# A change to a kernel

A Trainium2 kernel in raw Bass. Each change is traced through the code before it is run; then its result is given, and at the end why.

## The inputs

From the reference program:

~~~python
D_MODEL = 1024
BATCH = 1
SEQ = 512
DEPTH = 2
N_A_LAYERS = DEPTH // 2
N_B_LAYERS = DEPTH - N_A_LAYERS
CONV_WIDTH = 31
N_HEADS = 16
HEAD_DIM = D_MODEL // N_HEADS
D_FF = 4 * D_MODEL
D_PLE = 256
Q_BLOCK = 128
EPS = 1e-6
NEG_BIG = -1e30
DEPTH_2 = 1
LRU_WIDTH = 512
LRU_HEADS = 8
LRU_HEAD_DIM = LRU_WIDTH // LRU_HEADS
LRU_CONV = 4
LRU_C = 8.0
MOBA_HEADS = 8
MOBA_HEAD_DIM = 64
MOBA_WIDTH = MOBA_HEADS * MOBA_HEAD_DIM
MOBA_BLOCK = 256
MOBA_TOPK = 3
MOBA_Q_CHUNK = 16
MEM_LEN = 256
XATTN_HEADS = 4
XATTN_HEAD_DIM = 128
XATTN_WIDTH = XATTN_HEADS * XATTN_HEAD_DIM
N_BRANCH = 3
IN_COLS = 2 * LRU_WIDTH + 3 * MOBA_WIDTH + XATTN_WIDTH + N_BRANCH * D_MODEL
D_FF_2 = 3 * D_MODEL
FFN_CONV = 3
NORM_EPS = 1e-6
_drawn_inputs = setup_inputs
def setup_inputs(seed=0):
    out = dict(first_inputs(seed))
    for name, value in second_inputs(seed + 1).items():
        if name != "x":
            out[name + "_2"] = value
    return out
def setup_inputs(seed=0):
    import zlib
    import numpy as np
    out = dict(_drawn_inputs(seed))
    spreads = {}
    factors = {'mix_norm': 2.74,
     'conv_b_pw1': 5.219,
     'conv_b_dw': 2.767,
     'conv_ln_b': 5.596,
     'kv_norm': 4.45,
     'ple_norm': 8.0,
     'mix_norm_gain_2': 3.655,
     'lru_b_a_2': 29.157,
     'lru_b_x_2': 8.0,
     'mem_norm_gain_2': 8.0,
     'ffn_norm_gain_2': 10.471,
     'ffn_conv_b_2': 29.439,
     'final_norm_gain_2': 22.872,
     'lru_conv_b_2': 3.156}
    for name, (base, spread) in spreads.items():
        noise = np.random.default_rng([zlib.crc32(name.encode()), seed]).standard_normal(out[name].shape)
        drawn = base * np.exp(spread * noise) if base else spread * noise
        out[name] = __import__('jax').numpy.asarray(drawn.astype(out[name].dtype))
    for name, factor in factors.items():
        out[name] = (out[name] * factor).astype(out[name].dtype)
    return out
~~~

## The kernel

This version passes the check below. Parts that the changes do not touch are left out, as marked.

~~~python
from contextlib import ExitStack
import concourse.bass as bass
from concourse import mybir
F32 = mybir.dt.float32
F32R = mybir.dt.float32r
BF16 = mybir.dt.bfloat16
ALU = mybir.AluOpType
ACT = mybir.ActivationFunctionType
AX = mybir.AxisListType
P = 128
S = 512
D = 1024
KB = D // P
QB = S // P
SLAB = 16 * P
PART = SLAB // 2
RING = 4
AHEAD = RING - 1
TAPS = 31
POOL_TAPS = (9, 7, 7, 5)
PE_TAPS = (0, 0, 0, 5)
POOL_LEAD, CONV_LEAD = (4, 0, 0, 0), (11, 0, 0, 0)
EPS = 1e-6
MEM = 256
# ... lines 25 to 31 stand in the diff
PARAM_BLOCKS = [
    ("mix0", 8), ("mix1", 8), ("b_a1", 8), ("b_g1", 8), ("w_dw", 8 * TAPS), ("b_dw", 8), ("ln_g", 8), ("ln_b", 8),
    ("b_pw2", 8), ("kv", 8), ("ffn0", 8), ("ffn1", 8), ("ple0", 8), ("ple1", 8), ("final1", 8),
    ("mix2", 8), ("lru_w", 16), ("lru_b", 4), ("lru_ba", 4), ("lru_bx", 4), ("lam", 4), ("memg", 8),
# ... lines 36 to 42 left out
class Pos:
    def __init__(self, const, step=0, i=0):
        self.const, self.step, self.i = const, step, i
    def at(self, d=0):
        return self.const + d + self.step * self.i
    def slot(self, ring, d=0):
        return (self.const + d) % ring
    def turns(self, ring, d=0):
        assert self.step % ring == 0
        return (self.const + d) // ring + (self.step // ring) * self.i
    def plus(self, d):
        return Pos(self.const + d, self.step, self.i)
# ... lines 55 to 68 left out
def build(nc, hbm, out):
    led = Ledger()
    rows_of, freed_at, slab_at = [], [], []
    def phase(slabs=0, blks=0, rows=8, src=0, tiles=4, **more):
        at = {"slab": led.take("slab", slabs), "blk": led.take("blk", blks)}
# ... lines 74 to 76 left out
        for s, r in enumerate(of):
            b += 8 // r if r else tiles * (1 - s % 2)
# ... lines 79 to 90 left out
    memkv = phase(slabs=8, blks=8, rows=[8] * 4 + [0] * 4, src=8, tiles=2)
    ln = phase(split=8)
    pw2 = phase(slabs=8, src=12, blks=8, split=8, sq=8, acc=7, norm=1, stat=1)
# ... lines 94 to 100 left out
    gq = phase(slabs=8, blks=8, src=53)
# ... lines 102 to 125 left out
    with ExitStack() as ctx:
        def sb(name, shape, dt=F32, where=ctx):
            return where.enter_context(nc.sbuf_tensor(name, shape, dt))
        def sem(name):
            return ctx.enter_context(nc.semaphore(name))
# ... lines 131 to 140 left out
        inv_d = sb("inv_d", [P, P])
        ident, identb, tri = sb("ident", [P, P]), sb("identb", [P, P], BF16), sb("tri", [P, P], BF16)
        T = sb("T", [P, 4, S])
        U = sb("U", [P, 2, S])
        acc_sq, sqb = sb("acc_sq", [P, S]), sb("sqb", [P, 2, S])
# ... lines 146 to 149 left out
        rcol, colv = sb("rcol", [P, QB]), sb("colv", [P, QB])
        nmax, rsum, rinv = sb("nmax", [P, STATS]), sb("rsum", [P, STATS]), sb("rinv", [P, STATS])
        sp = sb("sp", [P, 8, 4])
        fin_gain, colv2 = sb("fin_gain", [P, KB]), sb("colv2", [P, QB])
        root, zeros = sb("root", [P, 2, QB]), sb("zeros", [P, QB])
# ... lines 155 to 160 left out
        with ExitStack() as lb:
            v_s, qT = sb("v_s", [P, QB, D], F32, lb), sb("qT", [P, KB, S], F32, lb)
# ... lines 163 to 169 left out
        with ExitStack() as lc:
# ... lines 171 to 178 left out
            with ExitStack() as c3:
                qm, vm = sb("qm", [P, 4, S], F32, c3), sb("vm", [P, QB, HALF], F32, c3)
# ... lines 181 to 184 left out
        km = mkv[:, :].rearrange("p (c s) -> p c s", c=4)
        big = u_pad[:, :, TAPS - 1:]
        bigs, proj_sb = (big, big1), kT
# ... lines 188 to 194 stand in the diff
        mem_sq = mkv[:, :].rearrange("p (k s) -> p k s", k=KB)
        SP_OPS = 9 + len(ATANH)
        conv_w, pool_w, prod_w = [], [], []
# ... lines 198 to 203 left out
        def pe_diag(s, n):
            return T[:, 2 * s, n * P:n * P + P] if n < 4 else U[:, 1, s * P:s * P + P]
        def conv_end(i, s=1):
            return conv_w[i].end + s + 1
        gp = ctx.enter_context(nc.psum_tensor("gp", [P, 4, S], F32))
        ms = ctx.enter_context(nc.psum_tensor("ms", [P, 4, S], F32))
# ... lines 210 to 228 left out
        m_hi, m_lo, p_hi_done, p_lo_done = sem("mem_hi"), sem("mem_lo"), sem("p_hi_done"), sem("p_lo_done")
        proj_stored, proj_back = [sem(f"proj_stored{i}") for i in range(2)], sem("proj_back")
        tap_done, pool_conv = sem("tap_product"), sem("pool_conv")
# ... lines 232 to 239 stand in the diff
        f_stat, f_v, f_exp, f_stored, f_chain = (
            sem("f_stat"), sem("f_v"), sem("f_exp"), sem("f_stored"), sem("f_chain"))
        wf_split, wf_hi_done, silu_done = sem("wf_split"), sem("wf_hi_done"), sem("silu_done")
# ... lines 243 to 248 left out
        c_eps, c_inv, root_done, diag_a, diag_v, row_done = (
# ... lines 250 to 252 left out
        diag_done, pe_tap_done = sem("tap_diagonal"), sem("pe_taps")
# ... lines 254 to 257 left out
        out_ready, stored = sem("out_ready"), sem("stored")
# ... lines 259 to 274 left out
        def _(q):
            def slab(pos, first):
                s = pos.slot(2)
                if not first:
                    q.wait_ge(w_lo_done, Pos(2 * pos.const, 2 * pos.step, pos.i).at(-2))
                at = Pos(slab_at[2 * pos.const], pos.step, pos.i).at()
                q.dma_start(raw[:, s], hbm["w"][at] if isinstance(at, int)
                            else hbm["w"][bass.ds(at, 1)].rearrange("a p n -> p (a n)")
                            ).then_inc(raw_ready[s], 16)
            def slabs(a, b):
                while a < 2:
                    slab(Pos(a), True)
                    a += 1
                while b > a:
                    n = 1
                    while a + n < b and slab_at[2 * (a + n)] == slab_at[2 * a] + n:
                        n += 1
                    if n % 2 or n < 4:
                        slab(Pos(a), False)
                        a += 1
                        continue
                    with q.Fori(0, n // 2) as i:
                        slab(Pos(a, 2, i), False)
                        slab(Pos(a + 1, 2, i), False)
                    a += n
# ... lines 300 to 313 left out
            q.dma_start(big, proj_hbm[0]).then_inc(proj_back, 16)
# ... lines 315 to 319 left out
            q.dma_start(negc_hbm, T[0:16, 3]).then_inc(f_stored, 16)
# ... lines 321 to 336 left out
            for t, name in ((wga, "w_a"), (wgx, "w_x")):
                q.wait_ge(wg_zero, 2)
                for hh in range(2):
                    q.dma_start(t[64 * hh:64 * hh + 64, :, 64 * hh:64 * hh + 64],
# ... lines 341 to 353 stand in the diff
            g.memset(identb[:], 0.0).then_inc(const_ready, 1)
            g.memset(tri[:], 0.0).then_inc(const_ready, 1)
            g.memset(inv_d[:], 1.0 / D).then_inc(const_ready, 1)
# ... lines 357 to 364 left out
            def slab(pos):
                src, at = part(pos)
                g.wait_ge(w_hi_done, pos.at(1))
                g.tensor_tensor(at(w_lo), src, f32(at(w_hi)), ALU.subtract).then_inc(w_lo_done, 1)
            def slabs(a, b):
                while a < b:
                    n = 1
                    while a + RING * n <= b and rows_of[a:a + RING] * n == rows_of[a:a + RING * n]:
                        n += 1
                    n -= 1
                    if n > 1:
                        with g.Fori(0, n) as i:
                            for s in range(RING):
                                slab(Pos(a + s, RING, i))
                        a += RING * n
                    else:
                        slab(Pos(a))
                        a += 1
            def add_taps(i, after):
                for n, (s, t) in enumerate(pool_w[i].steps):
                    g.wait_ge(tap_done, prod_w[i].at(s, t + 1))
                    if t >= 1:
                        g.wait_ge(pool_conv, pool_w[i].at(s, t - 1))
                    g.tensor_tensor(pool_sum[:, s], pool_sum[:, s], sqb[:, s], ALU.add).then_inc(pool_conv, 1)
                    for a in after.get(n, ()):
                        slab(Pos(a))
# ... lines 391 to 394 left out
                slab(Pos(s))
            add_taps(0, {0: [6], 3: [7], 6: [8], 9: [9], 12: [10], 15: [11]})
            p_low(0)
# ... lines 398 to 408 stand in the diff
            slabs(gq["slab"] + AHEAD, gxg["slab"] + AHEAD)
            g.wait_ge(lo_done, xat["split"] + 4)
            g.memset(wga[:], 0.0).then_inc(wg_zero, 1)
            g.memset(wgx[:], 0.0).then_inc(wg_zero, 1)
            g.memset(xap[:, :, 0:3], 0.0).then_inc(pad_zero, 1)
            slabs(gxg["slab"] + AHEAD, br[1]["slab"])
# ... lines 415 to 429 left out
            for a in range(AHEAD):
# ... lines 431 to 433 left out
            slabs(br[1]["slab"] + AHEAD, ffn2["slab"])
# ... lines 435 to 446 left out
        def _(pe):
# ... lines 448 to 456 left out
            def slab_ws(sp_, bp, x, k0=0, kk=8, n=S, ready=None, hook=None):
                s = sp_.slot(RING)
                cc = 8 // kk
                pe.wait_ge(w_lo_done, sp_.at(1))
                for c in range(cc):
                    b = free_bank(bp, c)
                    for k in range(kk):
                        if ready is not None and c == 0:
                            pe.wait_ge(lo_done, ready.at(k + 1))
                        at = (k * cc + c) * P
                        m = three(gp[:, b, 0:n], w_hi[:, s, at:at + P], w_lo[:, s, at:at + P],
                                  x[0][:, k0 + k, 0:n], x[1][:, k0 + k, 0:n], k == 0, k == kk - 1)
# ... lines 469 to 477 stand in the diff
                        xh, xl = x[0][:, k, t * P:t * P + P], x[1][:, k, t * P:t * P + P]
                        wh, wl = w_hi[:, s, at:at + 256], w_lo[:, s, at:at + 256]
                        m = three(gp[:, b, 0:256], xh, xl, wh, wl, k == 0, k == 7)
                    m.then_inc(blk_done, 1)
            def gemm(at, x, n_slabs=8, hook=None, ready=None):
                a = 0
                if hook or ready is not None:
# ... lines 485 to 495 left out
            def first_blocks(at, x, ready, n=2, hook=None, hook_k=8):
                sp_, bp = Pos(at["slab"]), Pos(at["blk"])
                banks = [free_bank(bp, c) for c in range(n)]
                for k in range(8):
# ... lines 500 to 502 left out
                    for c in range(n):
                        if k == 0:
                            pe.wait_ge(w_lo_done, sp_.at(c + 1))
                        s = sp_.slot(RING, c)
# ... lines 507 to 515 left out
            def stat(at, src_ready):
                pe.wait_ge(acc_done, src_ready)
                pe.matmul(ms[:, 0, :], inv_d[:], acc_sq[:], start=True, stop=True).then_inc(stat_done, 1)
            def col_stats():
                for t in range(QB):
                    m = pe.matmul(ms[:, 1, t:t + 1], acc_sq[:, t * P:t * P + P], inv_d[:, 0:1],
                                  start=True, stop=True, skip_group_check=True)
                m.then_inc(col_stat, 1)
            pe.wait_ge(const_ready, 8)
            def memory_stat():
                pe.wait_ge(msq_done, 1)
                pe.wait_ge(u_done, 1)
                for k in range(8):
                    m = pe.matmul(ms[:, 1, 0:MEM], inv_d[:], mem_sq[:, k], start=(k == 0), stop=(k == 7))
                m.then_inc(mstat_done, 1)
            def memory_turn():
                pe.wait_ge(mrstd_done, 1)
                pe.wait_ge(conv_done, conv_end(2, 0))
                for t in range(2):
                    m = pe.matmul(ms[:, 0, t:t + 1], U[:, 0, t * P:t * P + P], inv_d[:, 0:1], start=True, stop=True, skip_group_check=True)
# ... lines 536 to 542 left out
            def columns(src, at, start=True, stop=True):
                for t in range(QB):
                    m = pe.matmul(at[:, t:t + 1], src[:, t * P:t * P + P], inv_d[:, 0:1], start=start, stop=stop, skip_group_check=True)
                return m
            def clear_columns(at):
                pe.matmul(at[:, 0:QB], inv_d[:], zeros[:], start=True, stop=False, skip_group_check=True)
# ... lines 549 to 558 stand in the diff
            def pe_taps(s):
                pe.wait_ge(u_done, 7 + s)
                pe.wait_ge(diag_done, PE_TAPS[3] * (s + 1))
                for n in range(PE_TAPS[3]):
                    m = pe.matmul(ms[:, 1 + s, :], pe_diag(s, n), u_of(6 + s, TAPS - PE_TAPS[3] + n), start=(n == 0),
                                  stop=(n == PE_TAPS[3] - 1))
                m.then_inc(pe_tap_done, 1)
            first_blocks(pw1[0], A, x0["split"], hook=x_columns, hook_k=7)
            spread(0, x_diag, ms[:, 3])
            pair(0, 2)
            memory_stat()
            pair(1)
            pair(2)
# ... lines 572 to 579 stand in the diff
            pe.wait_ge(m_lo, 1)
            for s in range(4):
                slab_ws(Pos(memkv["slab"] + s), Pos(memkv["blk"] + s), M, n=MEM)
            def mean(k):
                pe.wait_ge(conv_done, conv_end(k // 2, k % 2))
                return pe.matmul(ms[:, 0, :], inv_d[:], big[:, k], start=(k == 0), stop=(k == 7), skip_group_check=True)
            pe.wait_ge(mcol_done, 1)
# ... lines 587 to 602 stand in the diff
                f = ffn[l]
                src = pw2 if l == 0 else wo
                gemm(f, X, ready=src["split"], hook=lambda: stat(f, src["acc"] + 7))
# ... lines 606 to 614 left out
            def kv_stats():
                stat(gq, gate[0]["acc"] + 7)
                col_stats()
            first_blocks(gq, B, gate[0]["split"], hook=kv_stats)
            rest_of(gq, B, 2, 8)
# ... lines 620 to 625 left out
            with pe.Fori(0, 2) as i:
                for s in range(2):
                    slab_xs(Pos(gv["slab"] + 2 * s, 4, i), Pos(gv["blk"] + 4 * s, 8, i), A, 4)
            def head_attention(at, n, queries, keys, values, before):
                t0, N = at["step"], 4 * n
                def S_(i):
                    j, qb = i // 4, ROW_TILE[i % 4]
                    w, bank = (qb + 1) * P, (ms, gp)[i % 2]
# ... lines 634 to 638 left out
                    for hh in range(2):
                        r = slice(64 * hh, 64 * hh + 64)
                        pe.matmul(bank[:, hh, 0:w], queries[r, j, qb * P:qb * P + P], keys[r, j, 0:w], start=True, stop=False)
                    for hh in range(2):
                        pe.matmul(bank[:, hh, qb * P:w], identb[:], tri[:], start=False, stop=True).then_inc(scored, 1)
# ... lines 644 to 652 left out
                def V_(i):
# ... lines 654 to 657 left out
                    for kb in range(qb + 1):
                        for hh in range(2):
                            c = j * P + 64 * hh
                            m = pe.matmul(gp[64 * hh:64 * hh + 64, 2 + j % 2, qb * P:qb * P + P], values[:, kb, c:c + 64],
                                          probT[(2 * i + hh) % 4][:, kb * P:kb * P + P], start=(kb == 0), stop=(kb == qb),
                                          skip_group_check=True)
# ... lines 664 to 674 left out
            def c_stats():
                pe.wait_ge(acc_done, gate[1]["acc"] + 7)
                columns(acc_sq, ms[:, 1])
                pe.wait_ge(fin_acc, 7)
                columns(acc_fin, ms[:, 1, QB:]).then_inc(col_stat, 1)
            first_blocks(gqx, A, fin["split"], n=3, hook=c_stats, hook_k=6)
            spread(2, fin_diag, ms[:, 0])
            rest_of(gqx, A, 3, 4)
            spread(3, var_diag, ms[:, 2])
            def memory_attention():
# ... lines 685 to 700 left out
                def V_(i):
# ... lines 702 to 707 left out
                    for kb in range(2):
                        m = pe.matmul(gp[:, 2 + j % 2, t * P:t * P + P], mv[:, kb, j * P:j * P + P],
                                      probT[i % 4][:, kb * P:kb * P + P], start=(kb == 0), stop=(kb == 1), skip_group_check=True)
# ... lines 711 to 751 left out
            for s in range(2):
                slab_xs(Pos(gvm["slab"] + 2 * s), Pos(gvm["blk"] + 4 * s), A, 4)
# ... lines 754 to 767 left out
            clear_columns(ms[:, 1])
            pe.wait_ge(acc_done, f["acc"] + 6)
            columns(acc_sq, ms[:, 1], False, False)
            pe.wait_ge(sq_done, f["sq"] + 8)
            columns(sqb[:, 1], ms[:, 1], False, True).then_inc(stat_x, 1)
            spread(4, end_diag, ms[:, 0])
            spread(4, end_diag, ms[:, 2])
        @block.scalar
        def _(act):
            def next_w(pos):
                if not pos.step and pos.const + AHEAD >= NS:
                    return
                src, at = part(pos, AHEAD)
                s = pos.slot(RING, AHEAD)
                act.wait_ge(raw_ready[s // 2], 16 * (pos.turns(RING, AHEAD) + 1))
                if pos.const > 0:
                    b = freed_at[pos.const - 1]
                    act.wait_ge(blk_done, Pos(b, freed_at[pos.const - 1 + pos.step] - b, pos.i).at())
                act.activation(at(w_hi), src, ACT.Copy).then_inc(w_hi_done, 1)
            def next_of(at, s):
                next_w(Pos(at["slab"] + s))
            def square(c, at):
                if c >= 3:
                    act.wait_ge(acc_done, at["acc"] + c - 2)
                dst = acc_sq[:] if c == 0 else sqb[:, c % 2]
                act.activation(dst, h[:, c], ACT.Square).then_inc(sq_done, 1)
# ... lines 794 to 816 left out
            def diagonal(n, diag):
                act.wait_ge(root_done, n + 1)
                for t in range(2, QB):
                    act.activation(diag[:, t * P:t * P + P], ident[:], ACT.Copy, scale=root[:, n % 2, t:t + 1]).then_inc(diag_a, 1)
# ... lines 821 to 825 left out
            diagonal(0, x_diag)
            next_w(Pos(0))
            def memory_squares():
                act.wait_ge(mem_ready, 16)
                act.activation(mem_sq, mem_raw[:], ACT.Square).then_inc(msq_done, 1)
# ... lines 831 to 835 left out
            def sigmoid(i, s):
                wait_evac(act, Pos(pw1[i]["blk"]), 2 * s + 1)
                act.activation(T[:, 2 * s + 1], T[:, 2 * s + 1], ACT.Sigmoid, bias=col("b_g1", 2 * i + s)).then_inc(sg_done, 1)
            def tap_products(i, after, hooks):
                for n, (s, t) in enumerate(prod_w[i].steps):
# ... lines 841 to 847 left out
                    else:
                        if t >= 2:
                            act.wait_ge(pool_conv, pool_w[i].at(s, t - 2))
                        m = act.activation(sqb[:, s], src, ACT.Copy, scale=col("w_dw", 8 * t + c))
                    m.then_inc(tap_done, 1)
                    for a in after.get(n, ()):
                        next_w(Pos(a - AHEAD))
# ... lines 855 to 867 left out
            def diagonals(s):
                act.wait_ge(row_done, 1)
# ... lines 870 to 875 left out
            def memory_high():
                act.wait_ge(mscaled, 8)
                act.activation(M[0], mem_raw[:], ACT.Copy).then_inc(m_hi, 1)
            def memory_root():
                act.wait_ge(mvar_done, 1)
                act.activation(U[:, 0, 0:MEM], var[:, 0:MEM], ACT.Sqrt).then_inc(mrstd_done, 1)
            def memory_values(s):
                bp = Pos(memkv["blk"] + 4 + 2 * s)
                if not s:
                    act.wait_ge(mcol_done, 1)
                for t in range(2):
                    wait_blk(act, bp, t)
                    act.activation(mv[:, t, 256 * s:256 * s + 256], gp[:, bp.slot(4, t), 0:256], ACT.Copy, scale=mcol[:, t:t + 1]
                                   ).then_inc(evac[bp.slot(4, t)], 1)
            sigmoid(0, 0)
            next_w(Pos(1))
            next_w(Pos(2))
# ... lines 893 to 900 left out
            next_w(Pos(17 - AHEAD))
            p_high(1)
            tap_products(2, {2: [18], 4: [19], 6: [20], 9: [21], 11: [22]},
                         {1: lambda: diagonals(0), 3: lambda: diagonals(1), 5: lambda: sigmoid(3, 0), 10: lambda: sigmoid(3, 1),
# ... lines 905 to 917 stand in the diff
            for k in range(8):
                act.wait_ge(normed, k + 1)
                if k >= 2:
                    act.wait_ge(lo_done, ln["split"] + k - 1)
# ... lines 922 to 934 stand in the diff
                next_w(pos)
                act.wait_ge(full, fu.at(k + 1))
                act.activation(H_[0][:, k], U[:, k % 2], ACT.Copy).then_inc(hi_done, 1)
            def last_norm_parts(c):
# ... lines 939 to 942 left out
                dst = acc_fin[:] if c == 0 else U[:, c % 2]
                act.activation(dst, h[:, c], ACT.Square, scale=col("final1", c)).then_inc(fin_sq, 1)
                act.activation(a_hi[:, c], h[:, c], ACT.Copy, scale=fin_gain[:, c:c + 1]).then_inc(hi_done, 1)
            def ffn_layer(l, X, H_):
                f = ffn[l]
                fu = f["full"]
                for k in range(8):
                    if k == 0:
                        finish_norm(pw2 if l == 0 else wo)
                    up_hi(Pos(f["slab"] + k), Pos(fu), H_, k)
                with act.Fori(0, 3) as i:
                    for s in range(8):
                        next_w(Pos(f["slab"] + 8 + s, 16, i))
                    for k in range(8):
                        up_hi(Pos(f["slab"] + 16 + k, 16, i), Pos(fu + 8, 8, i), H_, k)
                for k in range(8):
                    next_of(f, 56 + k)
                    prep(k, X, "ple%d" % l, f, lambda: wait_evac(act, Pos(f["blk"] + 56), k))
                g = gate[l]
                for c in range(9):
                    if c < 8:
                        next_of(g, c)
# ... lines 965 to 967 left out
                        act.activation(ms[:, 2 + c % 2], T[:, c % 2], ACT.Sigmoid).then_inc(sg_done, 1)
# ... lines 969 to 977 left out
            for s in range(8):
                next_of(gq, s)
# ... lines 980 to 988 left out
            for s in range(8):
                next_of(gk, s)
                if s == 0:
                    act.wait_ge(f_v, 2)
                    act.activation(T[0:16, 2], T[0:16, 1], ACT.Exp, scale=-1.0).then_inc(f_exp, 1)
            for s in range(4):
                next_of(gv, 2 * s)
                next_of(gv, 2 * s + 1)
# ... lines 997 to 1027 left out
            next_of(gqx, 0)
            act.wait_ge(col_var, 2)
            root_of(2, colv2[:], 2.0 ** 20)
            diagonal(2, fin_diag)
            act.activation(rcol[:], colv2[:], ACT.Sqrt).then_inc(col_done, 1)
            root_of(3, colv[:], 2.0 ** 20)
            diagonal(3, var_diag)
            for s in range(1, 4):
                next_of(gqx, s)
            def memory_attention():
# ... lines 1038 to 1052 left out
                for i in range(N + 3):
# ... lines 1054 to 1059 left out
                    if i in (9, 13):
                        next_of(gxg, i // 4 - 2)
                H_(3)
            memory_attention()
            def branch(n):
                at = br[n]
                for half in range(2):
                    bp = Pos(at["blk"] + 8 * half)
                    for s in range(6):
                        next_of(at, 6 * half + s)
                        if s < 4:
                            wait_evac(act, bp, s)
                            act.activation(T[:, s], T[:, s], ACT.Sigmoid).then_inc(sg_done, 1)
            for s in range(2, 8):
                next_of(gxg, s)
# ... lines 1075 to 1094 left out
            def gate_sigmoid(half, s):
                wait_evac(act, Pos(br[2]["blk"] + 8 * half), s)
                act.activation(T[:, s], T[:, s], ACT.Sigmoid).then_inc(sg_done, 1)
            for half in range(2):
                for s in range(2):
                    next_of(br[2], 6 * half + s)
# ... lines 1101 to 1128 left out
            def gu(sp_, gl, fu, k):
# ... lines 1130 to 1136 left out
                act.activation(T[:, k % 2], T[:, k % 2], ACT.Gelu_apprx_tanh, bias=bias).then_inc(gelu_done, 1)
                act.wait_ge(full, fu.at(k + 1))
                act.activation(a_hi[:, k], U[:, k % 2], ACT.Copy).then_inc(hi_done, 1)
            for k in range(8):
                gu(Pos(f["slab"] + 2 * k), Pos(0), Pos(f["full"]), k)
            with act.Fori(0, 2) as i:
                for s in range(8):
                    next_w(Pos(f["slab"] + 16 + s, 24, i))
                for k in range(8):
                    gu(Pos(f["slab"] + 24 + 2 * k, 24, i), Pos(24, 24, i), Pos(f["full"] + 8, 8, i), k)
            for k in range(8):
                next_of(f, 64 + k)
# ... lines 1149 to 1155 left out
            diagonal(4, end_diag)
            act.wait_ge(row_done, 6)
            act.activation(rstd[:], ms[:, 2], ACT.Copy).then_inc(rows_copied, 1)
        @block.vector
        def _(v):
            def tt(o, a, b, op):
                return v.tensor_tensor(o, a, b, op)
            def stt(o, a, s, b, op0, op1):
                return v.scalar_tensor_tensor(o, a, s, b, op0, op1)
            def low(at, n, o, full_ap, hi):
                v.wait_ge(hi_done, at + n + 1)
                tt(o, full_ap, f32(hi), ALU.subtract).then_inc(lo_done, 1)
# ... lines 1168 to 1170 left out
            def add_square(at, k):
# ... lines 1172 to 1176 left out
                tt(acc_sq[:], acc_sq[:], sqb[:, k % 2], ALU.add).then_inc(acc_done, 1)
# ... lines 1178 to 1184 left out
            def norm(at):
# ... lines 1186 to 1188 left out
                v.tensor_scalar(var[:], ms[:, 0], EPS, None, ALU.add).then_inc(eps_done, 1)
                finish_var(at)
            def norm_col(n):
                v.wait_ge(col_stat, n + 1)
                v.tensor_scalar(colv[:], ms[:, 1, 0:QB], EPS, None, ALU.add).then_inc(col_eps, 1)
                v.wait_ge(col_eps, n + 1)
                v.reciprocal(colv[:], colv[:]).then_inc(col_var, 1)
            def scaled(o, bp, c):
                wait_blk(v, bp, c)
                b = bp.slot(4, c)
                tt(o, gp[:, b], rstd[:], ALU.mult).then_inc(evac[b], 1)
            v.wait_ge(par_ready, 16)
            tt(fin_gain[:], col("final1", 0, KB), col("mix2", 0, KB), ALU.mult).then_inc(fin_gain_done, 1)
            for s in range(2):
                src, at = part(Pos(s))
                v.wait_ge(w_hi_done, s + 1)
                tt(at(w_lo), src, f32(at(w_hi)), ALU.subtract).then_inc(w_lo_done, 1)
# ... lines 1206 to 1209 left out
            def inverse_column(n, src):
                v.tensor_scalar(colv[:], src, EPS, 2.0 ** -20, ALU.add, ALU.mult).then_inc(c_eps, 1)
                v.wait_ge(c_eps, n + 1)
                v.reciprocal(colv[:], colv[:]).then_inc(c_inv, 1)
            def diagonal(n, diag):
                v.wait_ge(root_done, n + 1)
                for t in range(2):
                    v.tensor_scalar(diag[:, t * P:t * P + P], ident[:], root[:, n % 2, t:t + 1], None, ALU.mult).then_inc(diag_v, 1)
            v.wait_ge(stat_x, 1)
            inverse_column(0, ms[:, 1, 0:QB])
            v.wait_ge(const_ready, 8)
            diagonal(0, x_diag)
            v.wait_ge(pad_zero, 1)
            def out_a(i, s):
# ... lines 1224 to 1226 left out
                tt(ms[:, 1 + s], gp[:, b], rstd[:], ALU.mult).then_inc(evac[b], 1)
            def out_g(i, s):
                scaled(T[:, 2 * s + 1], Pos(pw1[i]["blk"]), 2 * s + 1)
            def make_u(i, s):
# ... lines 1231 to 1233 left out
                stt(u_of(c, TAPS - 1), ms[:, 1 + s], col("b_a1", c), T[:, 2 * s + 1], ALU.add, ALU.mult).then_inc(u_done, 1)
            def tap(i, s, n):
                c, t = 2 * i + s, POOL_TAPS[i] + n
                src, sum_ = u_of(c, t), conv_bank(i, s)
                if n == 0 and i == 3:
                    v.wait_ge(pe_tap_done, s + 1)
                    m = stt(sum_, src, col("w_dw", 8 * t + c), sum_, ALU.mult, ALU.add)
# ... lines 1241 to 1245 left out
                else:
                    v.wait_ge(conv_done, conv_w[i].at(s, n - 1))
                    m = stt(sum_, src, col("w_dw", 8 * t + c), sum_, ALU.mult, ALU.add)
                m.then_inc(conv_done, 1)
            def whole(i, s):
                v.wait_ge(conv_done, conv_w[i].at(s, TAPS - POOL_TAPS[i] - PE_TAPS[i] - 1))
                v.wait_ge(pool_conv, pool_w[i].at(s, POOL_TAPS[i] - 2))
                tt(u_of(2 * i + s, TAPS - 1), conv_bank(i, s), pool_sum[:, s], ALU.add).then_inc(conv_done, 1)
            def memory_norm():
                v.wait_ge(mstat_done, 1)
                v.tensor_scalar(var[:, 0:MEM], ms[:, 1, 0:MEM], EPS, None, ALU.add).then_inc(meps_done, 1)
# ... lines 1257 to 1261 left out
            def memory_keys():
                for c in range(4):
                    bp = Pos(memkv["blk"])
                    wait_blk(v, bp, c)
                    tt(mk[:, c, :], gp[:, bp.slot(4, c), 0:MEM], U[:, 0, 0:MEM], ALU.mult).then_inc(evac[bp.slot(4, c)], 1)
            def conv(i):
                for s, n in conv_w[i].steps:
# ... lines 1269 to 1276 left out
                    if i == 0 and s == 1 and n == STAT_TAP:
# ... lines 1278 to 1285 left out
                    if i == 3 and s == 1 and n == COLUMN_TAP:
                        memory_column()
                    if i == 3 and s == 1 and n == KEYS_TAP:
# ... lines 1289 to 1291 left out
            v.wait_ge(row_done, 1)
# ... lines 1293 to 1297 left out
            conv(0)
            conv(1)
            conv(2)
            conv(3)
# ... lines 1302 to 1308 stand in the diff
            for k in range(9):
                if k < 8:
                    tt(big[:, k], big[:, k], ms[:, 1], ALU.mult).then_inc(normed, 1)
                if k == 1:
                    wait_blk(v, Pos(memkv["blk"]), 7)
                if k >= 1:
                    low(ln["split"], k - 1, b_lo[:, k - 1], U[:, (k - 1) % 2], b_hi[:, k - 1])
            for k in range(9):
                if k < 8:
                    bp = Pos(pw2["blk"])
                    wait_blk(v, bp, k)
                    stt(h[:, k], gp[:, bp.slot(4, k)], col("b_pw2", k), h[:, k], ALU.add, ALU.add).then_inc(evac[bp.slot(4, k)], 1)
                if k >= 1:
                    prep(pw2, k - 1, A, "ffn0")
            def up_block(bp, c, spl, H_, k):
                scaled(T[:, k % 4], bp, c)
                wait_evac(v, bp, c)
                stt(U[:, k % 2], T[:, k % 4], 0.0, T[:, k % 4], ALU.max, ALU.mult).then_inc(full, 1)
                if k >= 1:
                    low_hid(spl, H_, k - 1)
            def low_hid(spl, H_, k):
                v.wait_ge(hi_done, spl.at(k + 1))
                tt(H_[1][:, k], U[:, k % 2], f32(H_[0][:, k]), ALU.subtract).then_inc(lo_done, 1)
            def add_h(bp, k):
                wait_blk(v, bp, k)
                b = bp.slot(4, k)
                tt(h[:, k], gp[:, b], h[:, k], ALU.add).then_inc(evac[b], 1)
            def ffn_layer(l, X, H_):
                f = ffn[l]
                n = pw2 if l == 0 else wo
# ... lines 1339 to 1358 left out
                scaled(T[:, 0], bp, 0)
                for c in range(9):
                    if c < 7:
                        scaled(T[:, (c + 1) % 2], bp, c + 1)
                    if c < 8:
# ... lines 1364 to 1366 left out
                        tt(ms[:, 2 + c % 2], ms[:, 2 + c % 2], bigs[l][:, c], ALU.mult).then_inc(gm_done, 1)
                        v.wait_ge(gm_done, g["gm"] + c + 1)
                        tt(h[:, c], ms[:, 2 + c % 2], h[:, c], ALU.add).then_inc(hg_done, 1)
                    if c >= 1:
                        if l == 0:
                            prep(g, c - 1, B, "mix1")
                        else:
# ... lines 1374 to 1377 left out
                            if k >= 1:
# ... lines 1379 to 1381 left out
                                tt(acc_fin[:], acc_fin[:], U[:, k % 2], ALU.add).then_inc(fin_acc, 1)
# ... lines 1383 to 1386 left out
            for k in range(8):
                bp = Pos(gq["blk"])
# ... lines 1389 to 1394 left out
                if k == 5:
                    v.wait_ge(wf_hi_done, 1)
                    tt(wf_lo[:, :, 0:16], wf[:], f32(wf_hi[:, :, 0:16]), ALU.subtract).then_inc(wf_split, 1)
            def v_blocks(at, dst, n):
                for s in range(n):
                    for t in range(QB):
# ... lines 1401 to 1406 left out
            f_, ax, e, z, z2, pl = T[R, 0], T[R, 1], T[R, 2], T[R, 3], U[R, 0], U[R, 1]
# ... lines 1408 to 1412 left out
            def log1p_z(e, z, z2, rd, lk):
                lk(v.tensor_scalar(z2, e, 2.0, None, ALU.add))
                lk(v.reciprocal(rd, z2))
                lk(tt(z, e, rd, ALU.mult))
                lk(tt(z2, z, z, ALU.mult))
            def log1p_series(z, z2, pl, lk):
                lk(v.tensor_scalar(pl, z2, ATANH[-1], None, ALU.mult))
                for cf in ATANH[-2::-1]:
                    lk(stt(pl, pl, cf, z2, ALU.add, ALU.mult))
                lk(stt(pl, pl, 1.0, z, ALU.add, ALU.mult))
            for k in range(8):
                scaled(kT[:, k], Pos(gk["blk"]), k)
                if k == 0:
                    v.wait_ge(f_stat, 1)
                    link(tt(f_, ms[R, 2], rstd[R], ALU.mult))
                    v.tensor_scalar(f_, f_, par[R, COL["b_f"]:COL["b_f"] + 1], None, ALU.add).then_inc(f_v, 1)
# ... lines 1429 to 1435 left out
                if k == 5:
# ... lines 1437 to 1439 left out
                    v.tensor_tensor_scan(z, z2, pl, 0.0, ALU.mult, ALU.add).then_inc(f_v, 1)
            v.wait_ge(col_done, 1)
            v_blocks(gv, v_s, 4)
            def head_attention(at, X, k0, n, bias_of, ready):
                t0, N = at["step"], 4 * n
                def B_(s):
# ... lines 1446 to 1453 left out
                    v.tensor_tensor_reduce(prob_of[2 * qb + hh][:, 0:w], (ms, gp)[s // 2 % 2][:, hh, 0:w], bias_of(2 * j + hh, qb, w), -1.0, 3e38,
                                           ALU.add, ALU.min, nmax[:, s % 8:s % 8 + 1]).then_inc(biased, 1)
# ... lines 1456 to 1463 left out
                def L_(j):
                    v.wait_ge(hi_done, at["split"] + j + 1)
                    tt(X[1][:, k0 + j], gp[:, 2 + j % 2], f32(X[0][:, k0 + j]), ALU.subtract).then_inc(lo_done, 1)
# ... lines 1467 to 1506 left out
            tt(colv2[:], colv2[:], colv[:], ALU.mult).then_inc(col_var, 1)
            diagonal(2, fin_diag)
            diagonal(3, var_diag)
            v.wait_ge(row_done, 3)
# ... lines 1511 to 1516 left out
            v.wait_ge(row_done, 4)
            v.tensor_copy(var[:], ms[:, 2]).then_inc(fin_rows, 1)
            def memory_attention():
# ... lines 1520 to 1531 left out
                def L_(j):
                    v.wait_ge(hi_done, at["split"] + j + 1)
                    tt(b_lo[:, 4 + j], gp[:, 2 + j % 2], f32(b_hi[:, 4 + j]), ALU.subtract).then_inc(lo_done, 1)
# ... lines 1535 to 1543 left out
            def branch(n, last=False):
                at = br[n]
                for half in range(2):
# ... lines 1547 to 1551 left out
                    for c in range(4):
# ... lines 1553 to 1555 left out
                        if n == 2:
                            tt(m, gp[:, b], T[:, c], ALU.mult).then_inc(evac[b], 1)
                        else:
                            tt(T[:, c], gp[:, b], T[:, c], ALU.mult).then_inc(evac[b], 1)
                            wait_evac(v, bp, 4 + c)
                            tt(m, m, T[:, c], ALU.add).then_inc(gm_done, 1)
# ... lines 1562 to 1594 left out
            def lru_scan(j):
                link_l(v.tensor_tensor_scan(ms[:, 2], km[:, 2], ms[:, 3], 0.0, ALU.mult, ALU.add))
                v.wait_ge(gelu_done, j + 1)
                tt(ms[:, 3], ms[:, 2], ga[:, j], ALU.mult).then_inc(l_y, 1)
# ... lines 1599 to 1602 left out
            def gate_out(half, c):
# ... lines 1604 to 1607 left out
                tt(merged[:, 4 * half + c], gp[:, b], T[:, c], ALU.mult).then_inc(evac[b], 1)
# ... lines 1609 to 1655 left out
            def gu(bp, gl, ge, spl, k, w_of):
# ... lines 1657 to 1659 left out
                v.tensor_scalar(T[:, g], gpad[:, g, 0:S], w_of(k, 0), None, ALU.mult).then_inc(g_chain, 1)
                for t in range(1, 3):
                    v.wait_ge(g_chain, gl.at(3 * k + t))
                    stt(T[:, g], gpad[:, g, t:t + S], w_of(k, t), T[:, g], ALU.mult, ALU.add).then_inc(g_chain, 1)
# ... lines 1664 to 1666 left out
                tt(U[:, g], T[:, 2 + g], T[:, g], ALU.mult).then_inc(full, 1)
# ... lines 1668 to 1686 left out
            v.wait_ge(row_done, 5)
# ... lines 1688 to 1780 left out
~~~

## The check

Each version is built for the chip and then run in the instruction-level simulator with its race detector on. The run must end, and the outputs must be finite and agree with the reference within bounds. A version can fail by a data race, a semaphore race, a deadlock, NaN or inf, wrong values, a read of memory that it has not written, or a refusal by the build. The simulator fills memory that was never written with NaN and refuses most reads of bytes that still belong to an earlier tile.

## Change 1, to the kernel above

~~~diff
--- before.py
+++ after.py
@@ -25,7 +25,7 @@
 HALF = 512
 NEG = -1e30
 OUT_TAP, U_TAP = ((7, 14), (3, 10), (6, 14)), ((17, 20), (8, 14), (10, 18))
-STAT_TAP, COLUMN_TAP, KEYS_TAP = 3, 4, 13
+STAT_TAP, COLUMN_TAP, KEYS_TAP = 3, 4, 11
 STATS = 8
 ROW_TILE = (0, 3, 1, 2)
 ATANH = [1.0 / (2 * k + 1) for k in range(1, 9)]
@@ -188,7 +188,8 @@
         prob, probT = T, (U[:, 1, :], acc_sq, sqb[:, 0, :], sqb[:, 1, :])
         prob_of = (T[:, 2, 3 * P:], T[:, 3, 3 * P:], U[:, 0, 0:2 * P], U[:, 0, 2 * P:],
                    T[:, 2, 0:3 * P], T[:, 3, 0:3 * P], T[:, 0, :], T[:, 1, :])
-        x_diag, ln_diag, fin_diag, var_diag, end_diag = T[:, 0], T[:, 0], T[:, 2], T[:, 3], T[:, 2]
+        x_diag, ln_diag, fin_diag, var_diag, end_diag = T[:, 0], T[:, 1], T[:, 2], T[:, 3], T[:, 2]
+        lsq = (T[:, 0], T[:, 1], T[:, 2], T[:, 3], U[:, 0], U[:, 1], sqb[:, 0], sqb[:, 1])
         dt_i = mybir.dt.int32
         M = [b_lo[:, 4 * i:4 * i + 4].rearrange("p a (c s) -> p (a c) s", c=2) for i in range(2)]
         mcol = sb("mcol", [P, 2])
@@ -232,8 +233,8 @@
         full = sem("full")
         sg_done = sem("sigmoid_done")
         u_done, conv_done = sem("u_done"), sem("conv_done")
-        mean_done, centred, csq_done, cvar_done, normed = (
-            sem("mean_done"), sem("centred"), sem("csq_done"), sem("cvar_done"), sem("normed"))
+        mean_done, centred, csq_done, cvar_done, cpair_done, normed = (
+            sem("mean_done"), sem("centred"), sem("csq_done"), sem("cvar_done"), sem("cpair_done"), sem("normed"))
         gm_done, hg_done = sem("gated"), sem("h_gated")
         h_done = sem("h_done")
         fin_gain_done, fin_sq, fin_acc, fin_chain = sem("fin_gain"), sem("fin_sq"), sem("fin_acc"), sem("fin_chain")
@@ -341,13 +342,13 @@
                                 hbm[name][:, hh].rearrange("j i o -> i j o")).then_inc(wg_ready, 16)
             slabs(gxg["slab"] // 2 + 3, NS // 2)
             o_v = out
-            for a, b in ((2, 4), (4, 6), (0, 2), (6, 7), (7, 8)):
+            for a, b in ((2, 4), (4, 6), (6, 8), (0, 2)):
                 if a:
                     q.wait_ge(out_ready, b - 2)
                 else:
                     q.wait_ge(out_first, 2)
                 q.dma_start(o_v[:, a:b], h[:, a:b]).then_inc(stored, 16)
-            q.wait_ge(stored, 80)
+            q.wait_ge(stored, 64)
         @block.gpsimd
         def _(g):
             g.memset(ident[:], 0.0).then_inc(const_ready, 1)
@@ -398,11 +399,15 @@
             add_taps(1, {0: [12], 2: [13], 5: [14], 8: [15], 10: [16]})
             slab(Pos(17))
             p_low(1)
-            add_taps(2, {2: [18], 4: [19], 6: [20], 9: [21], 11: [22]})
             g.wait_ge(m_hi, 1)
             g.tensor_tensor(M[1], mem_raw[:], f32(M[0]), ALU.subtract).then_inc(m_lo, 1)
+            add_taps(2, {2: [18], 4: [19], 6: [20], 9: [21], 11: [22]})
             add_taps(3, {1: [23], 3: [24], 4: [25], 5: [26], 7: [27]})
-            slabs(pw2["slab"], gq["slab"] + AHEAD)
+            slab(Pos(pw2["slab"]))
+            for n, k in enumerate((0, 2, 4)):
+                g.wait_ge(csq_done, k + 2)
+                g.tensor_tensor(lsq[k], lsq[k], lsq[k + 1], ALU.add).then_inc(cpair_done, 1)
+            slabs(pw2["slab"] + 1, gq["slab"] + AHEAD)
             g.wait_ge(hg_done, gate[0]["hg"] + 8)
             g.memset(f32(wf_hi[:]), 0.0).then_inc(wf_zero, 1)
             g.memset(f32(wf_lo[:]), 0.0).then_inc(wf_zero, 1)
@@ -469,9 +474,9 @@
                     m.then_inc(blk_done, 1)
                     if hook and c == 0:
                         hook()
-            def slab_xs(sp_, bp, x, tiles, first=0):
+            def slab_xs(sp_, bp, x, tiles):
                 pe.wait_ge(w_lo_done, sp_.at(2))
-                for t in range(first, first + tiles):
+                for t in range(tiles):
                     b = free_bank(bp, t)
                     for k in range(8):
                         s, at = sp_.slot(RING, k // 4), k % 4 * 256
@@ -549,10 +554,7 @@
             def spread(n, diag, bank):
                 pe.wait_ge(diag_v, 2 * n + 2)
                 pe.wait_ge(diag_a, 2 * n + 2)
-                for t in range(QB):
-                    m = pe.matmul(bank[:, t * P:t * P + P], inv_d[:], diag[:, t * P:t * P + P], start=True, stop=True,
-                                  skip_group_check=True)
-                m.then_inc(row_done, 1)
+                pe.matmul(bank, inv_d[:], diag, start=True, stop=True).then_inc(row_done, 1)
             def x_columns():
                 pe.wait_ge(acc_done, x0["acc"] + 7)
                 columns(acc_sq, ms[:, 1]).then_inc(stat_x, 1)
@@ -572,8 +574,8 @@
             project(0, 0)
             project(0, 1)
             pair(3)
+            pe_taps(0)
             project(1, 0)
-            pe_taps(0)
             pe_taps(1)
             project(1, 1)
             memory_turn()
@@ -587,16 +589,16 @@
             for k in range(6):
                 mean(k)
             slab_xs(Pos(memkv["slab"] + 4), Pos(memkv["blk"] + 4), M, 2)
-            slab_xs(Pos(memkv["slab"] + 6), Pos(memkv["blk"] + 6), M, 1)
+            slab_xs(Pos(memkv["slab"] + 6), Pos(memkv["blk"] + 6), M, 2)
             mean(6)
             mean(7).then_inc(mean_done, 1)
-            for k in range(8):
-                pe.wait_ge(csq_done, k + 1)
-                if k == 0:
-                    clear_columns(ms[:, 3])
-                columns(sqb[:, k % 2], ms[:, 3], False, k == 7).then_inc(cvar_done, 1)
+            clear_columns(ms[:, 3])
+            for n, k in enumerate((0, 2, 4)):
+                pe.wait_ge(cpair_done, n + 1)
+                columns(lsq[k], ms[:, 3], False, False)
+            pe.wait_ge(cpair_done, 4)
+            columns(lsq[6], ms[:, 3], False, True).then_inc(cvar_done, 1)
             spread(1, ln_diag, ms[:, 1])
-            slab_xs(Pos(memkv["slab"] + 6), Pos(memkv["blk"] + 6), M, 1, 1)
             first_blocks(pw2, B, ln["split"])
             rest_of(pw2, B, 2, 8)
             def ffn_layer(l, X, H_):
@@ -905,13 +907,15 @@
                           12: lambda: projected(1, 0, 4)})
             tap_products(3, {4: [23], 5: [24], 6: [25], 7: [26], 9: [27]}, {1: lambda: projected(1, 4, 5), 3: lambda: projected(1, 5, 8)})
             memory_values(0)
+            memory_values(1)
+            next_w(Pos(28 - AHEAD))
+            next_w(Pos(29 - AHEAD))
             act.wait_ge(proj_stored[1], 16)
             for k in range(8):
                 act.wait_ge(centred, k + 1)
-                if k >= 2:
-                    act.wait_ge(cvar_done, k - 1)
-                act.activation(sqb[:, k % 2], big[:, k], ACT.Square).then_inc(csq_done, 1)
-            next_w(Pos(28 - AHEAD))
+                act.activation(lsq[k], big[:, k], ACT.Square).then_inc(csq_done, 1)
+            next_w(Pos(30 - AHEAD))
+            next_w(Pos(31 - AHEAD))
             act.wait_ge(c_inv, 2)
             root_of(1, colv[:])
             diagonal(1, ln_diag)
@@ -922,13 +926,10 @@
                 act.activation(U[:, k % 2], big[:, k], ACT.Silu, bias=col("ln_b", k), scale=col("ln_g", k)).then_inc(silu_done, 1)
                 act.wait_ge(silu_done, k + 1)
                 act.activation(b_hi[:, k], U[:, k % 2], ACT.Copy).then_inc(hi_done, 1)
-                if k == 0:
-                    next_w(Pos(29 - AHEAD))
-            memory_values(1)
-            next_w(Pos(30 - AHEAD))
             def add_and_prep(at, X, gain, split_at=None, bp0=None):
                 for k in range(8):
-                    next_of(at, k)
+                    if at is not pw2 or k:
+                        next_of(at, k)
                     prep(k, X, gain, at, lambda: wait_evac(act, Pos(at["blk"]), k))
             add_and_prep(pw2, A, "ffn0")
             def up_hi(pos, fu, H_, k):
@@ -1302,7 +1303,9 @@
             v.wait_ge(mean_done, 1)
             for k in range(8):
                 tt(big[:, k], big[:, k], ms[:, 0], ALU.subtract).then_inc(centred, 1)
-            v.wait_ge(cvar_done, 8)
+            v.wait_ge(csq_done, 8)
+            tt(lsq[6], lsq[6], lsq[7], ALU.add).then_inc(cpair_done, 1)
+            v.wait_ge(cvar_done, 1)
             inverse_column(1, ms[:, 3, 0:QB])
             diagonal(1, ln_diag)
             v.wait_ge(row_done, 2)
~~~

### Trace

1. The diff, in order.
 - `KEYS_TAP` 13→11: the vector tap at which `memory_keys` runs.
 - `ln_diag` moves from `T[:, 0]` to `T[:, 1]`; new `lsq` is eight [P, 512] views (T0..T3, U0, U1, sqb0, sqb1).
 - New semaphore `cpair_done`.
 - Output DMAs go from five to four; the final `stored` wait goes from 80 to 64.
 - GpSimd: `m_hi` wait and `M[1]` move before `add_taps(2)`; `slab(28)` and three pair adds precede `slabs(29, ..)`.
 - `slab_xs` loses `first`; `spread` becomes one 512-column matmul.
 - PE: `pe_taps(0)` moves before `project(1, 0)`; memory slab 26/27 does both tiles; the columns sum four pairs.
 - Scalar: `memory_values(1)` and slabs 28, 29 move before the squares, 30, 31 after; squares go to `lsq[k]`; `next_of(pw2, 0)` is dropped.
 - Vector: adds `lsq[6] += lsq[7]`, and waits `cvar_done` 1 instead of 8.

2. `KEYS_TAP` = 11. Conv 3 gives the vector engine 31-5-5 = 21 taps per strip, so n = 11 exists. `memory_keys` waits for memkv blocks 0..3. The PE reaches these after `memory_turn`, which waits `conv_end(2, 0)`, and after `m_lo`. Slab 23's high part is on the scalar queue at product index 4 of `tap_products(3)`. Does any of that need vector tap 12 or 13? Nothing printed does. `COLUMN_TAP` = 4 still comes first.

3. Outputs. `(2,4),(4,6),(6,8)` wait `out_ready` 2, 4, 6, and `(0,2)` waits `out_first` 2. Four DMAs of 16 make 64. The counts agree, though the `out_ready` increments themselves are left out.

4. `M[1]` moved up. Can `g.wait_ge(m_hi, 1)` block GpSimd before `add_taps(2)` while the scalar queue needs those adds? The call of `memory_high` is not among the printed scalar lines. The printed `tap_products(2)` and `(3)` hooks do not contain it, so it appears to stand in the omitted lines before `p_high(1)`. On that reading it precedes everything that waits for the moved adds. The omitted lines are not decisive here.

5. `pe_taps(0)` moved. It waits `u_done` 7 and `diag_done` 5. The diagonals are scalar hooks 1 and 3, `sigmoid(3, 0)` is hook 5, and `U_TAP` third entry puts `make_u(3, 0)` at vector tap 10. `projected(1, 0, 4)`, which needs `project(1, 0)`, is hook 12, and slab 22 is loaded at index 11. So the prerequisites sit earlier on the scalar queue than the first need of `project(1, 0)`, and no cycle is visible. Its bank `ms[:, 1]` is still guarded by `u_done`.

6. Memory tiles. Blocks 4..7 reuse banks freed by `memory_keys` (all four evacuated there) and are evacuated by `memory_values(0)` and `(1)`, now both before the squares. `mean(6)` and `mean(7)` follow. The vector's `wait_blk(.., 7)` before overwriting `b_lo` remains and is met earlier. No stall.

7. Slab ledger. `add_taps(3)` ends at 27, so `pw2["slab"]` is 28 and memkv is 20..27. The scalar engine loads 28, 29, then 30, 31; `add_and_prep(pw2)` skips k = 0 (slab 31) and continues with 32 at k = 1. Each index appears once, in order. Slab 31 waits `freed_at[27]`, satisfied before `mean_done`. Raw pair 15 needs `w_lo_done` 28, given by slab 27. GpSimd does 28, then 29 on; `Pos(a, RING, i)` keeps a step of 4 from any start.

8. Buffers of `lsq`. The scalar engine writes T, U and sqb after `centred`, which follows `mean_done`, which follows `mean(7)`. The Trainium skill's TensorE page says MATMULs complete in program order, so the `pe_taps` reads of T0, T2 and U1 are over. The vector reads of T1, T3 and U0 precede `centred` on its strict FIFO. The pool adds from sqb precede `whole(3, s)` through `pool_conv`. `ln_diag` (T1) is written after `c_inv`, hence after `cvar_done`, which needs all four pair increments.

9. `spread`. `bank` and `diag` are [P, 512] fp32, one PSUM bank. `diag_v` and `diag_a` counts of 2n+2 are unchanged, and the columns are independent. `clear_columns(ms[:, 3])` runs after `mean(7)`, which waits `conv_end(3, 1)`. Sound.

10. `cpair_done`. GpSimd runs
 `g.wait_ge(csq_done, k + 2)` for k = 0, 2, 4, then the add with `.then_inc(cpair_done, 1)`.
 The vector engine runs
 `v.wait_ge(csq_done, 8)` then `tt(lsq[6], lsq[6], lsq[7], ALU.add).then_inc(cpair_done, 1)`.
 The PE runs `pe.wait_ge(cpair_done, n + 1)` for n = 0, 1, 2, reading `lsq[0]`, `lsq[2]`, `lsq[4]`, then waits 4 and reads `lsq[6]`.
 Two engines raise one semaphore. Is the vector increment forced to be the fourth?
 Its only gate is `csq_done` 8, raised by the scalar engine. The scalar squares wait for `centred`, not for any pair sum, so all eight can finish while GpSimd is still on its first add. GpSimd first has `slab(28)` to finish. Nothing on the vector queue waits for a GpSimd add.

11. A concrete order: `csq_done` reaches 8 and GpSimd has finished adds 0 and 2, so `cpair_done` = 2. The vector add finishes and makes it 3. `pe.wait_ge(cpair_done, 3)` passes and `columns(lsq[4], ..)` reads U0 while GpSimd may still be writing `lsq[4] + lsq[5]`. Likewise the vector increment alone could meet wait 1. Only the wait for 4 is unambiguous. Does timing save it? Time is not an order: GpSimd's two-input adds are about 2.6 cycles per element in the skill's GPSIMD page, some 1.1 µs for 512, against about 0.6 µs per scalar square, so the third GpSimd add and the vector add fall close together. Elsewhere the printed code splits such pairs per engine (`diag_a` and `diag_v`).

12. Weighing. Layout, counts, slab order and bank reuse hold on the printed lines. The fault is the shared `cpair_done`: the PE waits for 1, 2 and 3 can be met by increments from either GpSimd or the vector engine, with no order between them. That lack of order exists on every schedule, while an overlapping read of `lsq[4]` is only possible on some. The forecast is a semaphore race at the `cpair_done` waits, with a data race on `lsq[4]` as the second form.

Verdict before the run: it fails with a semaphore race (chance of passing: 7 in 100).

### Result

The version failed with a semaphore race.

~~~text
SemaphoreRace: DVE (I-12430) increments semaphore 159:cpair_done from 3 to 4 and is not ordered after PE (I-1759)'s wait for it >= 1, which can be met by Pool (I-633) (incremented it to 1) and also by this update: on hardware the wait may pass after either.
~~~

## Trying a fix

Steps 10 to 12 found this. Pool (I-633) is the GpSimd add that makes `cpair_done` 1, DVE (I-12430) is the vector add making it 4, and PE (I-1759) waits for 1. A `cpair_done` wait of 3 before the vector add orders its increment after all three GpSimd ones.

~~~diff
--- before.py
+++ after.py
@@ -1305,4 +1305,5 @@
                 tt(big[:, k], big[:, k], ms[:, 0], ALU.subtract).then_inc(centred, 1)
             v.wait_ge(csq_done, 8)
+            v.wait_ge(cpair_done, 3)
             tt(lsq[6], lsq[6], lsq[7], ALU.add).then_inc(cpair_done, 1)
             v.wait_ge(cvar_done, 1)
~~~

The vector increment now follows the three GpSimd increments, so the PE waits for 1, 2 and 3 count only those, and 4 is always the vector add. No cycle arises: the GpSimd adds need slab 28 and `csq_done` up to 6, neither of which needs the vector add. No semaphore or space is added. What remains is a second fault in the moved buffers or left-out lines that this race hid. Chance of passing: 88 in 100.

The patched version passed the check.

The pass confirms that ordering the vector increment after the three GpSimd ones cures the fault in the simulator; the patched version was not run on a chip. The patch adds more order than the data needs: `lsq[6]` and `lsq[7]` depend on no GpSimd sum, so the overlap of the vector add with the GpSimd adds is given up. The second fault that the forecast allowed for did not appear. The printed code shows no other place to mend.

## Why change 1 failed

A wait for at least a count is safe from an increment that it did not count if that increment is ordered after the wait, or after the increments that it counted; the vector increment here had neither order. The message gives the first half; the second is settled from the tools' source, and the patch uses it. Before the change the squares and columns used `csq_done`, raised by the scalar engine, and `cvar_done`, raised by the PE.

A chip could be harmed (not run): the engines synchronize only through semaphores, as the Trainium skill's architecture page states, so an early vector increment lets `columns(lsq[k], ...)` read a sum GpSimd has not finished.

The trace in hindsight. The forecast of the trace was right, and steps 10 and 11 decided it. The last sentence of step 10 is too wide: `whole` waits for `pool_conv`, which GpSimd's tap adds raise, and `v.wait_ge(cvar_done, 1)` follows the pair sums; it holds for the pair adds, up to the vector add. Recounted: 31 - 5 - 5 = 21; 4 × 16 = 64; 2 × 15 - 2 = 28; 512 × 2.6 / 1.2 GHz is about 1.1 µs; 186 + 0.833 × 512 is about 0.61 µs.

Step 4 rested on an unseen call of `memory_high`; steps 2 and 5 leaned partly on omitted hooks. The patched version's pass settles these doubts for the simulator only. The possible early read of `lsq[4]` in steps 11 and 12 is the same fault's consequence. It is absent from the patched version, where the third increment of `cpair_done` is always GpSimd's.

To carry over. When more than one engine raises a semaphore and a consumer waits for intermediate counts, check that each increment that a wait does not count is ordered after that wait or after the increments that it counts; otherwise add that order, or give each engine its own semaphore.
